# A change to a kernel

A Trainium2 kernel in Tile for eight cores. Each change is traced through the code before it is run; then its result is given, and at the end why.

## The inputs

From the reference program:

~~~python
D_MODEL = 2048
BATCH = 1
SEQ = 1024
DEPTH = 1
PLE_DIM = 256
ATTN_WIDTH = D_MODEL // 2
POOL_WIDTH = D_MODEL - ATTN_WIDTH
HEAD_DIM = 64
N_HEADS = ATTN_WIDTH // HEAD_DIM
N_KV_HEADS = max(1, N_HEADS // 8)
KV_GROUP = N_HEADS // N_KV_HEADS
WINDOW = 128
BLOCK = WINDOW
POOL_WINDOWS = (2, 4, 8, 16)
N_POOL_GROUPS = len(POOL_WINDOWS)
POOL_GROUP_DIM = POOL_WIDTH // N_POOL_GROUPS
REL_BUCKETS = 32
REL_MAX_DIST = 128
LN_EPS = 1e-5
DEEPNORM_ALPHA = (2.0 * DEPTH) ** 0.25
DEEPNORM_BETA = (8.0 * DEPTH) ** -0.25
Q_COLS = N_HEADS * HEAD_DIM
KV_COLS = N_KV_HEADS * HEAD_DIM
SPLIT_SIZES = (Q_COLS, KV_COLS, KV_COLS, ATTN_WIDTH, POOL_WIDTH, POOL_WIDTH)
SPLIT_POINTS = tuple(int(c) for c in np.cumsum(SPLIT_SIZES)[:-1])
IN_COLS = int(sum(SPLIT_SIZES))
kernel_name = "hymba_swa_sink_pool_deepnorm"
_drawn_inputs = setup_float32
def setup_float32(seed: int = 0) -> dict:
    key = jax.random.key(0)
    ks = jax.random.split(key, 14)
    f32 = jnp.float32
    x = jax.random.normal(ks[0], (BATCH, SEQ, D_MODEL), f32)
    p = jax.random.normal(ks[1], (DEPTH, BATCH, SEQ, PLE_DIM), f32)
    w_in = jax.random.normal(ks[2], (DEPTH, D_MODEL, IN_COLS), f32) * D_MODEL ** -0.5
    b_in = jax.random.normal(ks[3], (DEPTH, IN_COLS), f32) * 0.02
    w_out = jax.random.normal(ks[4], (DEPTH, D_MODEL, D_MODEL), f32) * (D_MODEL ** -0.5 * DEEPNORM_BETA)
    attn_sinks = jax.random.normal(ks[5], (DEPTH, N_HEADS), f32) * 0.5
    rel_bias = jax.random.normal(ks[6], (REL_BUCKETS, N_HEADS), f32) * 0.1
    w_pool = jax.random.normal(ks[7], (DEPTH, N_POOL_GROUPS, POOL_GROUP_DIM, POOL_GROUP_DIM), f32) * POOL_GROUP_DIM ** -0.5
    pool_scale = 1.0 + 0.1 * jax.random.normal(ks[8], (DEPTH, POOL_WIDTH), f32)
    w_ple = jax.random.normal(ks[9], (DEPTH, PLE_DIM, D_MODEL), f32) * PLE_DIM ** -0.5
    w_gate_ple = jax.random.normal(ks[10], (DEPTH, D_MODEL, D_MODEL), f32) * D_MODEL ** -0.5
    ln_gain = 1.0 + 0.02 * jax.random.normal(ks[11], (DEPTH, D_MODEL), f32)
    ln_bias = 0.02 * jax.random.normal(ks[12], (DEPTH, D_MODEL), f32)
    return {"x": x, "p": p, "w_in": w_in, "b_in": b_in, "w_out": w_out,
            "attn_sinks": attn_sinks, "rel_bias": rel_bias, "w_pool": w_pool,
            "pool_scale": pool_scale, "w_ple": w_ple, "w_gate_ple": w_gate_ple,
            "ln_gain": ln_gain, "ln_bias": ln_bias}
def setup_float32(seed=0):
    import zlib
    import numpy as np
    out = dict(_drawn_inputs(seed))
    spreads = {}
    factors = {'b_in': 8.0,
     'attn_sinks': 61.315,
     'rel_bias': 26.333,
     'pool_scale': 3.58,
     'ln_gain': 8.44,
     'ln_bias': 8.442}
    for name, (base, spread) in spreads.items():
        noise = np.random.default_rng([zlib.crc32(name.encode()), seed]).standard_normal(out[name].shape)
        drawn = base * np.exp(spread * noise) if base else spread * noise
        out[name] = __import__('jax').numpy.asarray(drawn.astype(out[name].dtype))
    for name, factor in factors.items():
        out[name] = (out[name] * factor).astype(out[name].dtype)
    return out
def setup_inputs():
    return {k: jnp.asarray(v).astype(jnp.bfloat16) for k, v in setup_float32(0).items()}
~~~

## The kernel

This version passes the check below.

~~~python
import numpy as np
import ml_dtypes
import concourse.bass as bass
import concourse.mybir as mybir
from concourse.libnrt import (
    PhysicalAddress,
    get_dma_mask_from_physical,
    logical_to_physical_core_id,
)
from concourse.kernels.custom_comms.operand import DstId, remote_transfer
BF = mybir.dt.bfloat16
F32 = mybir.dt.float32
ACT = mybir.ActivationFunctionType
ALU = mybir.AluOpType
AX = mybir.AxisListType
ALPHA = float(2.0**0.25)
NEG = -1e30
COL4 = ("core_b", "hbm")
OQ, OKV, OG, OU, OP = 0, 1024, 1280, 2304, 3328
C_ID, C_J, C_A, C_A0, C_AP, C_AH, C_PEN, C_W = 0, 128, 256, 384, 512, 528, 544, 545
def input_shard_spec():
    return {
        "x": (None, "core_a", None),
        "p": (None, None, "core_a", None),
        "w_out": (None, None, COL4),
        "w_gate_ple": (None, None, COL4),
        "w_ple": (None, None, COL4),
        "ln_gain": (None, COL4),
        "ln_bias": (None, COL4),
        "attn_sinks": (None, COL4),
        "rel_bias": (None, COL4),
        "w_pool": (None, COL4, None, None),
        "pool_scale": (None, COL4),
    }
def _constants():
    tab = np.zeros((8, 128, C_W), np.float32)
    t = np.arange(128)
    for pid in range(8):
        r, c = divmod(pid, 4)
        w = 2 ** (c + 1)
        lag = t[None, :] - t[:, None]
        inside = (lag >= 0) & (lag < w)
        eye = np.eye(128)
        main = inside / w - eye
        first = inside / np.minimum(t + 1, w)[None, :] - eye
        lagp = lag + 128
        prev = ((lagp >= 0) & (lagp < w)) / w
        tab[pid, :, C_ID : C_ID + 128] = eye
        tab[pid, :, C_J : C_J + 128] = eye[::-1]
        tab[pid, :, C_A : C_A + 128] = main
        tab[pid, :, C_A0 : C_A0 + 128] = first if r == 0 else main
        tab[pid, :, C_AP : C_AP + 16] = prev[:, :16]
        tab[pid, :, C_AH : C_AH + 16] = prev[:, :16] * (r == 1)
        tab[pid, :, C_PEN] = NEG if r == 0 else 0.0
    return tab.astype(ml_dtypes.bfloat16)
def _onehot():
    j = np.arange(384)
    d = 255 - j
    ok = (d >= 0) & (d < 128)
    df = np.maximum(d, 1).astype(np.float32)
    large = 16 + (np.log(df / np.float32(16)) / np.float32(np.log(8.0)) * np.float32(16)).astype(np.int32)
    b = np.where(d < 16, np.maximum(d, 0), np.minimum(large, 31))
    oh = np.zeros((33, 384), np.float32)
    oh[np.where(ok, b, 32), j] = 1.0
    return oh.astype(ml_dtypes.bfloat16)
def _routes(arm, targets):
    src = int(arm) % 128
    first = arm.logical - arm.logical % 8
    free, per, res = 0xFFFF, 16 // len(targets), []
    for t in targets:
        phys = logical_to_physical_core_id(first + t, arm.node_id_4, trn_type="TRN2")
        ok = get_dma_mask_from_physical(src, phys) & free
        mask = sum(1 << e for e in [e for e in range(16) if ok >> e & 1][:per])
        free &= ~mask
        pa = PhysicalAddress.from_phys(phys)
        res.append((t, DstId(rid=pa.rid, pnc=pa.pnc), mask))
    return res
def kernel(tc, ins, outs):
    nc = tc.nc
    out = outs[0]
    PE, V, S, G, SP = nc.tensor, nc.vector, nc.scalar, nc.gpsimd, nc.sync
    pid = nc.partition_id()
    c4 = pid % 4
    r2 = pid // 4
    hk = c4 // 2
    sp_pid = SP.partition_id()
    x, p, w_in, b_in = ins["x"], ins["p"], ins["w_in"], ins["b_in"]
    cst_d = nc.inline_tensor(_constants(), name="core_tables")
    id_d = nc.inline_tensor(np.eye(128).astype(ml_dtypes.bfloat16), name="identity")
    oh_d = nc.inline_tensor(_onehot(), name="bucket_onehot")
    l_d = nc.dram_tensor("hankel_lines", [4, 384], BF)
    with (
        tc.sbuf_pool(name="sb", bufs=1) as sb,
        tc.sbuf_pool(name="wk", bufs=2) as wk,
        tc.psum_pool(name="ps", bufs=1) as ps,
    ):
        def acc(name="acc"):
            return ps.tile([128, 512], F32, name=name, tag="acc", bufs=4)
        def tp(name="tp"):
            return ps.tile([128, 1024], BF, name=name, tag="tp", bufs=2)
        kv_all = sb.tile([128, 9, 256], BF, name="kv_all")
        uh_all = sb.tile([128, 8, 256], BF, name="uh_all")
        bT = sb.tile([128, 8, 512], BF, name="bT")
        aT = [sb.tile([128, 8, 256], BF, name=f"aT{h}") for h in range(2)]
        st_all = [sb.tile([128, 8, 12 if i == 3 else 6], F32, name=f"st_all{i}") for i in range(4)]
        obuf = [sb.tile([128, 2, 4, 512], BF, name=f"obuf{i}") for i in range(4)]
        shared = [kv_all[:, 1:9, :], uh_all[96:128], bT[:]] + [t[:] for t in aT + st_all + obuf]
        with (
            tc.collective(replica_groups=[list(range(8))], shared_outs=shared, sems=24) as cc,
            tc.manual_schedule(),
        ):
            s_kv, s_uh, s_b, s_a0, s_a1 = cc.sems[:5]
            s_a = [s_a0, s_a1]
            s_st = cc.sems[5:9]
            s_o = [cc.sems[9:14], cc.sems[14:19]]
            s_l = cc.sems[19:24]
            ident_t = sb.tile([128, 128], BF, name="ident")
            ident = ident_t[:]
            S.dma_start(out=ident, in_=id_d[:, :])
            wz = sb.tile([128, 512], BF, name="wz", tag="t1")
            V.memset(wz[:], 0.0)
            warm = acc("warm")
            for _ in range(5):
                PE.matmul(warm[:], lhsT=wz[:, 0:128], rhs=wz[:], start=True, stop=True)
            xn = sb.tile([128, 4, 2048], BF, name="xn", tag="big")
            wkv = sb.tile([128, 16, 256], BF, name="wkv", tag="w1")
            wu = sb.tile([128, 16, 256], BF, name="wu", tag="w2")
            wgp = sb.tile([128, 16, 256], BF, name="wgp")
            wq = sb.tile([128, 16, 256], BF, name="wq")
            wg = sb.tile([128, 16, 256], BF, name="wg")
            xv = x[0].rearrange("(i p) d -> p i d", p=128)
            wv = w_in[0].rearrange("(k p) n -> p k n", p=128)
            def ld_w(eng, t, col, k0, k1):
                eng.dma_start(out=t[:, k0:k1, :], in_=wv[:, k0:k1, col])
            def ld_x(a0, a1):
                SP.dma_start(out=xn[:, :, a0:a1], in_=xv[:, :, a0:a1])
            ucol = bass.ds(c4 * 256 + OU, 256)
            ld_x(0, 256)
            ld_x(256, 512)
            ld_w(SP, wu, ucol, 0, 4)
            ld_x(512, 1024)
            ld_w(SP, wu, ucol, 4, 8)
            ld_x(1024, 1536)
            ld_w(SP, wu, ucol, 8, 12)
            ld_x(1536, 2048)
            ld_w(SP, wkv, bass.ds(OKV, 256), 0, 8)
            ld_w(SP, wkv, bass.ds(OKV, 256), 8, 16)
            ld_w(SP, wu, ucol, 12, 16)
            cst = sb.tile([128, C_W], BF, name="cst")
            SP.dma_start(out=cst[:], in_=cst_d[bass.ds(pid, 1)].rearrange("o p f -> (o p) f"))
            cols = sb.tile([128, 8], BF, name="cols")
            for n, off in ((0, OQ), (2, OG), (4, OP)):
                SP.dma_start(
                    out=cols[:, n : n + 2],
                    in_=b_in[0, bass.ds(c4 * 256 + off, 256)].rearrange("(j p) -> p j", p=128),
                )
            SP.dma_start(out=cols[:, 6:8], in_=ins["pool_scale"][0].rearrange("(j p) -> p j", p=128))
            sink = sb.tile([128, 4], BF, name="sink")
            SP.dma_start(out=sink[:], in_=ins["attn_sinks"][0:1, :].broadcast_to([128, 4]))
            for k in (0, 8):
                ld_w(SP, wq, bass.ds(c4 * 256 + OQ, 256), k, k + 8)
            oh = sb.tile([33, 384], BF, name="oh")
            G.dma_start(out=oh[:], in_=oh_d[:, :])
            relb = sb.tile([33, 4], BF, name="relb")
            V.memset(relb[32:33, :], NEG)
            G.dma_start(out=relb[0:32, :], in_=ins["rel_bias"][:, :])
            kvb = sb.tile([128, 256], BF, name="kvb")
            G.dma_start(out=kvb[:], in_=b_in[0:1, OKV : OKV + 256].broadcast_to([128, 256]))
            V.memset(kv_all[:, 0, :], 0.0)
            mhalf = sb.tile([128, 1], F32, name="mhalf")
            V.memset(mhalf[:], -0.5)
            xT = sb.tile([128, 16, 512], BF, name="xT")
            xTo = sb.tile([128, 16, 128], BF, name="xTo", tag="t4")
            up = [acc("up0"), acc("up1")]
            def xpose(g):
                t = tp("xtp")
                for kk in range(2):
                    kd = 2 * g + kk
                    for i in range(4):
                        o = kk * 512 + i * 128
                        PE.transpose(t[:, o : o + 128], xn[:, i, kd * 128 : (kd + 1) * 128], ident)
                dst = xT[:, 2 * g : 2 * g + 2, :]
                src = t[:].rearrange("p (k t) -> p k t", k=2)
                if g % 2 == 0:
                    V.tensor_copy(out=dst, in_=src)
                else:
                    S.copy(out=dst, in_=src)
                G.tensor_copy(out=xTo[:, 2 * g : 2 * g + 2, :], in_=xT[:, 2 * g : 2 * g + 2, bass.ds(c4 * 128, 128)])
            def umm(g):
                for k in (2 * g, 2 * g + 1):
                    for i in range(4):
                        PE.matmul(
                            up[i // 2][:, (i % 2) * 256 : (i % 2) * 256 + 256],
                            lhsT=xT[:, k, i * 128 : (i + 1) * 128],
                            rhs=wu[:, k, :],
                            start=k == 0 and i % 2 == 0,
                            stop=k == 15,
                            skip_group_check=True,
                        )
            for g in range(8):
                xpose(g)
                if g > 0:
                    umm(g - 1)
                if g == 5:
                    lp = acc("lp")
                    PE.matmul(lp[0:4, 0:384], lhsT=relb[:], rhs=oh[:], start=True, stop=True)
                    ls = sb.tile([4, 384], BF, name="ls")
                    V.tensor_copy(out=ls[:], in_=lp[0:4, 0:384])
                    SP.dma_start(out=l_d[:, :], in_=ls[:])
                    hank = sb.tile([128, 4, 256], BF, name="hank", tag="t2")
                    l_ap = l_d[:, :]
                    SP.dma_start(
                        out=hank[:],
                        in_=bass.AP(tensor=l_ap.tensor, offset=l_ap.offset, ap=[[1, 128], [384, 4], [1, 256]]),
                    )
            kvp = acc("kvp")
            for k in range(16):
                PE.matmul(kvp[:, 0:256], lhsT=xTo[:, k, :], rhs=wkv[:, k, :], start=k == 0, stop=k == 15)
            kvo = sb.tile([128, 256], BF, name="kvo")
            V.tensor_add(out=kvo[:], in0=kvp[:, 0:256], in1=kvb[:])
            inc = cc.remote_dma_broadcast_einops(
                kv_all[:, 1:9, :], kvo[:], remote_sem=s_kv, repeat="R p f -> S p R f"
            )
            cc.wait_inc(s_kv, inc, acquire=[kv_all[:, 1:9, :]])
            umm(7)
            u = sb.tile([128, 4, 256], BF, name="u")
            for h2 in (1, 0):
                S.copy(out=u[:, 2 * h2 : 2 * h2 + 2, :], in_=up[h2][:].rearrange("p (i n) -> p i n", i=2))
            inc = cc.remote_dma_broadcast_einops(
                uh_all[96:128], u[96:128, 3, :], remote_sem=s_uh, repeat="R p f -> S p R f"
            )
            cc.wait_inc(s_uh, inc, acquire=[uh_all[96:128]])
            gain = sb.tile([128, 512], BF, name="gain")
            G.dma_start(out=gain[:], in_=ins["ln_gain"][0:1, :].broadcast_to([128, 512]))
            lnb = sb.tile([128, 512], BF, name="lnb", tag="t1")
            G.dma_start(out=lnb[:], in_=ins["ln_bias"][0:1, :].broadcast_to([128, 512]))
            for k in (0, 8):
                ld_w(SP, wg, bass.ds(c4 * 256 + OG, 256), k, k + 8)
            wpool = sb.tile([128, 2, 256], BF, name="wpool")
            SP.dma_start(out=wpool[:], in_=ins["w_pool"][0, 0].rearrange("(k p) n -> p k n", p=128))
            for k in (0, 8):
                ld_w(SP, wgp, bass.ds(c4 * 256 + OP, 256), k, k + 8)
            wgate = sb.tile([128, 16, 512], BF, name="wgate", tag="big")
            woutb = sb.tile([128, 8, 512], BF, name="woutb", tag="w1")
            wouta = sb.tile([128, 8, 512], BF, name="wouta", tag="w2")
            wple = sb.tile([128, 2, 512], BF, name="wple")
            xr = sb.tile([128, 4, 512], BF, name="xr", tag="t4")
            wgv = ins["w_gate_ple"][0].rearrange("(k p) n -> p k n", p=128)
            wov = ins["w_out"][0].rearrange("(k p) n -> p k n", p=128)
            SP.dma_start(out=wple[:], in_=ins["w_ple"][0].rearrange("(k p) n -> p k n", p=128))
            pn = sb.tile([128, 4, 256], BF, name="pn", tag="t2")
            SP.dma_start(out=pn[:], in_=p[0, 0].rearrange("(i p) d -> p i d", p=128))
            SP.dma_start(out=xr[:], in_=xv[:, :, bass.ds(c4 * 512, 512)])
            for k in (0, 8):
                SP.dma_start(out=wgate[:, k : k + 8, :], in_=wgv[:, k : k + 8, :])
            SP.dma_start(out=woutb[:], in_=wov[:, 8:16, :])
            SP.dma_start(out=wouta[:], in_=wov[:, 0:8, :])
            colf = sb.tile([128, 8], F32, name="colf")
            V.tensor_copy(out=colf[:], in_=cols[:])
            hcol = sb.tile([128, 8], F32, name="hcol")
            V.tensor_scalar_mul(out=hcol[:], in0=cols[:], scalar1=0.5)
            sinkf = sb.tile([128, 4], F32, name="sinkf")
            V.tensor_copy(out=sinkf[:], in_=sink[:])
            def proj(w, j, name):
                a = acc(name)
                for k in range(16):
                    PE.matmul(a[:], lhsT=w[:, k, j * 128 : (j + 1) * 128], rhs=xT[:, k, :], start=k == 0, stop=k == 15)
                return a
            def silu_a(a, n):
                th = wk.tile([128, 512], BF, name="th")
                S.activation(out=th[:], in_=a[:], func=ACT.Tanh, bias=hcol[:, n : n + 1], scale=0.5)
                hb = wk.tile([128, 512], F32, name="hb", tag="f512", bufs=3)
                S.activation(out=hb[:], in_=a[:], func=ACT.Identity, bias=hcol[:, n : n + 1], scale=0.5)
                return th, hb
            def silu_b(th, hb, dst):
                V.scalar_tensor_tensor(out=dst, in0=th[:], scalar=1.0, in1=hb[:], op0=ALU.add, op1=ALU.mult)
            qT = sb.tile([128, 2, 512], BF, name="qT")
            def qproj(j):
                a = proj(wq, j, "q")
                V.tensor_scalar(
                    out=qT[:, j, :], in0=a[:], scalar1=colf[:, j : j + 1], scalar2=0.125, op0=ALU.add, op1=ALU.mult
                )
            ksel = sb.tile([128, 5, 2, 64], BF, name="ksel")
            vsel = sb.tile([128, 5, 64], BF, name="vsel")
            for d in range(2):
                V.tensor_copy(out=ksel[:, :, d, :], in_=kv_all[:, bass.ds(r2 * 4, 5), bass.ds(hk * 64, 64)])
            V.tensor_copy(out=vsel[:], in_=kv_all[:, bass.ds(r2 * 4, 5), bass.ds(hk * 64 + 128, 64)])
            qproj(0)
            kT = sb.tile([128, 640], BF, name="kT")
            t = tp("ktp")
            for j in range(5):
                PE.transpose(t[:, j * 128 : (j + 1) * 128], ksel[:, j].rearrange("p a d -> p (a d)"), ident)
            V.tensor_copy(out=kT[:], in_=t[:, 0:640])
            bias = sb.tile([128, 4, 256], BF, name="bias")
            bias0 = sb.tile([128, 4, 256], BF, name="bias0")
            for h2 in range(2):
                bp = acc("bp")
                PE.matmul(
                    bp[:], lhsT=cst[:, C_J : C_J + 128], rhs=hank[:, 2 * h2 : 2 * h2 + 2, :], start=True, stop=True
                )
                V.tensor_copy(out=bias[:, 2 * h2 : 2 * h2 + 2, :], in_=bp[:].rearrange("p (h k) -> p h k", h=2))
            V.tensor_copy(out=bias0[:, :, 128:256], in_=bias[:, :, 128:256])
            V.tensor_scalar(
                out=bias0[:, :, 0:128], in0=bias[:, :, 0:128], scalar1=cst[:, C_PEN : C_PEN + 1], scalar2=None, op0=ALU.add
            )
            uh = sb.tile([128, 256], BF, name="uh")
            V.memset(uh[:], 0.0)
            V.tensor_copy(out=uh[96:128, :], in_=uh_all[96:128, bass.ds(c4, 1), :].rearrange("p o f -> p (o f)"))
            qproj(1)
            sg = sb.tile([128, 2, 512], BF, name="sg")
            sgp = sb.tile([128, 2, 512], BF, name="sgp")
            ao = [sb.tile([128, 2, 256], BF, name=f"ao{h}") for h in range(2)]
            prs = {}
            pTs = {}
            def scores(i):
                bb = bias0 if i == 0 else bias
                sc = [ps.tile([128, 2, 256], F32, name="sc", tag="sc", bufs=2) for _ in range(2)]
                for h in range(4):
                    lo = (h % 2) * 64
                    PE.matmul(
                        sc[h % 2][:, h // 2, :],
                        lhsT=qT[lo : lo + 64, h // 2, i * 128 : (i + 1) * 128],
                        rhs=kT[lo : lo + 64, i * 128 : i * 128 + 256],
                        start=True,
                        stop=True,
                    )
                ss = wk.tile([128, 4, 256], F32, name="ss")
                mx = wk.tile([128, 4], F32, name="mx")
                for h in range(4):
                    V.tensor_tensor_reduce(
                        out=ss[:, h, :],
                        in0=sc[h % 2][:, h // 2, :],
                        in1=bb[:, h, :],
                        scale=1.0,
                        scalar=sinkf[:, h : h + 1],
                        op0=ALU.add,
                        op1=ALU.max,
                        accum_out=mx[:, h : h + 1],
                    )
                prs[i] = ss, mx
            def softmax(i):
                ss, mx = prs[i]
                nm = wk.tile([128, 4], F32, name="nm")
                V.tensor_scalar_mul(out=nm[:], in0=mx[:], scalar1=-1.0)
                es = wk.tile([128, 4], F32, name="es")
                V.tensor_sub(out=es[:], in0=sinkf[:], in1=mx[:])
                den = wk.tile([128, 4], F32, name="den")
                pr = wk.tile([128, 4, 256], BF, name="pr")
                for h in range(4):
                    S.activation(
                        out=pr[:, h, :], in_=ss[:, h, :], func=ACT.Exp, bias=nm[:, h : h + 1], accum_out=den[:, h : h + 1]
                    )
                S.activation(out=es[:], in_=es[:], func=ACT.Exp)
                prs[i] = (pr, den, es)
            def normal(i):
                pr, den, es = prs[i]
                V.tensor_add(out=den[:], in0=den[:], in1=es[:])
                rd = wk.tile([128, 4], F32, name="rd")
                V.reciprocal(out=rd[:], in_=den[:])
                for h in range(4):
                    V.tensor_scalar(
                        out=pr[:, h, :], in0=pr[:, h, :], scalar1=rd[:, h : h + 1], scalar2=None, op0=ALU.mult
                    )
            def step(i, w, j, n, dst, before=()):
                a = proj(w, j, "g")
                for f in before:
                    f()
                scores(i)
                t = silu_a(a, n)
                softmax(i)
                silu_b(*t, dst)
                normal(i)
            def transp(i):
                pr = prs[i][0]
                t = tp("ptp")
                for h in range(4):
                    for kk in range(2):
                        o = (h * 2 + kk) * 128
                        PE.transpose(t[:, o : o + 128], pr[:, h, kk * 128 : (kk + 1) * 128], ident)
                pT = wk.tile([128, 4, 2, 128], BF, name="pT")
                S.copy(out=pT[:], in_=t[:].rearrange("p (h k q) -> p h k q", h=4, k=2))
                pTs[i] = pT
            def pv(i):
                pT = pTs[i]
                av = acc("av")
                for h in range(4):
                    lo = (h % 2) * 64
                    for kk in range(2):
                        PE.matmul(
                            av[lo : lo + 64, (h // 2) * 128 : (h // 2) * 128 + 128],
                            lhsT=vsel[:, i + kk, :],
                            rhs=pT[:, h, kk, :],
                            start=kk == 0,
                            stop=kk == 1,
                        )
                V.tensor_tensor(
                    out=ao[i // 2][:, :, (i % 2) * 128 : (i % 2) * 128 + 128],
                    in0=av[:, 0:256].rearrange("p (j q) -> p j q", j=2),
                    in1=sg[:, :, i * 128 : (i + 1) * 128],
                    op=ALU.mult,
                )
            def gather(src, dst, sem):
                for arm in tc.SwitchCoreId([mybir.EngineType.Pool], n=256):
                    rk = arm.logical % 8
                    c = rk % 4
                    cc.remote_dma_fused(
                        [
                            remote_transfer(
                                dst_ids=[d],
                                dma_engine_mask=m,
                                remote_sem=sem.sem,
                                src=src[:],
                                dst=dst[:, 2 * c : 2 * c + 2, :],
                            )
                            for _, d, m in _routes(arm, range(rk - c, rk - c + 4))
                        ]
                    )
                cc.wait_inc(sem, 16, acquire=[dst[:]])
            res = sb.tile([128, 4, 512], F32, name="res")
            def gate(i):
                ts = slice(i * 128, (i + 1) * 128)
                gp_ = acc("gate")
                for k in range(16):
                    PE.matmul(gp_[:], lhsT=xT[:, k, ts], rhs=wgate[:, k, :], start=k == 0, stop=k == 15)
                pp = acc("ple")
                for k in range(2):
                    PE.matmul(pp[:], lhsT=pT2[:, k, ts], rhs=wple[:, k, :], start=k == 0, stop=k == 1)
                th = wk.tile([128, 512], F32, name="gth", tag="f512", bufs=3)
                S.activation(out=th[:], in_=gp_[:], func=ACT.Tanh, scale=0.5)
                V.scalar_tensor_tensor(out=th[:], in0=th[:], scalar=1.0, in1=pp[:], op0=ALU.add, op1=ALU.mult)
                V.scalar_tensor_tensor(out=res[:, i, :], in0=xr[:, i, :], scalar=ALPHA, in1=th[:], op0=ALU.mult, op1=ALU.add)
            step(0, wg, 0, 2, sg[:, 0, :])
            step(1, wg, 1, 3, sg[:, 1, :])
            pT2 = sb.tile([128, 2, 512], BF, name="pT2")
            t = tp("petp")
            for k in range(2):
                for i in range(4):
                    o = (k * 4 + i) * 128
                    PE.transpose(t[:, o : o + 128], pn[:, i, k * 128 : (k + 1) * 128], ident)
            S.mul(out=pT2[:], in_=t[:].rearrange("p (k t) -> p k t", k=2), mul=0.5)
            step(2, wgp, 0, 4, sgp[:, 0, :], [lambda: transp(0)])
            step(3, wgp, 1, 5, sgp[:, 1, :], [lambda: pv(0), lambda: transp(1)])
            diff = sb.tile([128, 2, 512], BF, name="diff")
            for ch in range(2):
                dp = acc("dp")
                cs = slice(ch * 128, ch * 128 + 128)
                for i in range(4):
                    o = i * 128
                    am = C_A0 if i == 0 else C_A
                    PE.matmul(dp[:, o : o + 128], lhsT=u[:, i, cs], rhs=cst[:, am : am + 128], start=True, stop=False)
                    ex = uh[:, cs] if i == 0 else u[:, i - 1, cs]
                    ea = C_AH if i == 0 else C_AP
                    PE.matmul(dp[:, o : o + 16], lhsT=ex, rhs=cst[:, ea : ea + 16], start=False, stop=True)
                V.tensor_copy(out=diff[:, ch, :], in_=dp[:])
            gate(0)
            pv(1)
            gather(ao[0], aT[0], s_a[0])
            transp(2)
            bo = sb.tile([128, 2, 512], BF, name="bo")
            for j in range(2):
                mp = acc("mp")
                for ch in range(2):
                    PE.matmul(
                        mp[:], lhsT=wpool[:, ch, j * 128 : (j + 1) * 128], rhs=diff[:, ch, :], start=ch == 0, stop=ch == 1
                    )
                V.scalar_tensor_tensor(
                    out=bo[:, j, :], in0=mp[:], scalar=colf[:, 6 + j : 7 + j], in1=sgp[:, j, :], op0=ALU.mult, op1=ALU.mult
                )
            gather(bo, bT, s_b)
            gate(1)
            pv(2)
            transp(3)
            gate(2)
            pv(3)
            gather(ao[1], aT[1], s_a[1])
            ys = {}
            def outproj(i):
                halves = 2 if i == 3 else 1
                w = 512 // halves
                y = wk.tile([128, 512], F32, name="y")
                st = wk.tile([128, halves * 6], F32, name=f"st{halves}")
                for h in range(halves):
                    c = slice(h * w, h * w + w)
                    op_ = acc("op")
                    for k in range(8):
                        PE.matmul(
                            op_[:, 0:w], lhsT=bT[:, k, i * 128 : (i + 1) * 128], rhs=woutb[:, k, c], start=k == 0, stop=False
                        )
                    for k in range(8):
                        PE.matmul(
                            op_[:, 0:w],
                            lhsT=aT[i // 2][:, k, (i % 2) * 128 : (i % 2) * 128 + 128],
                            rhs=wouta[:, k, c],
                            start=False,
                            stop=k == 7,
                        )
                    V.tensor_add(out=y[:, c], in0=op_[:, 0:w], in1=res[:, i, c])
                    V.bn_stats(out=st[:, h * 6 : h * 6 + 6], in_=y[:, c])
                inc = cc.remote_dma_broadcast_einops(
                    st_all[i][:], st[:], remote_sem=s_st[i], repeat="R p f -> S p R f"
                )
                cc.wait_inc(s_st[i], inc, acquire=[st_all[i][:]])
                ys[i] = y
            zs = {}
            def norm_a(i):
                y = ys[i]
                n = 12 if i == 3 else 6
                sts = wk.tile([128, 4, n], F32, name=f"sts{n}")
                V.tensor_copy(out=sts[:], in_=st_all[i][:, bass.ds(r2 * 4, 4), :])
                mv = wk.tile([128, 2], F32, name="mv")
                V.bn_aggr(out=mv[:], in_=sts[:].rearrange("p c s -> p (c s)"))
                ve = wk.tile([128, 1], F32, name="ve")
                V.tensor_scalar_add(out=ve[:], in0=mv[:, 1:2], scalar1=1e-5)
                rs = wk.tile([128, 1], F32, name="rs")
                G.tensor_tensor(out=rs[:], in0=ve[:], in1=mhalf[:], op=ALU.pow)
                z = wk.tile([128, 512], F32, name="z", tag="f512", bufs=3)
                for c in parts(i):
                    V.scalar_tensor_tensor(
                        out=z[:, c], in0=y[:, c], scalar=mv[:, 0:1], in1=gain[:, c], op0=ALU.subtract, op1=ALU.mult
                    )
                zs[i] = (z, rs)
            def parts(i):
                return [slice(0, 256), slice(256, 512)] if i == 3 else [slice(0, 512)]
            def norm_b(i):
                z, rs = zs[i]
                for n, c in enumerate(parts(i)):
                    o = obuf[i][:, 0, 0, c]
                    V.scalar_tensor_tensor(out=o, in0=z[:, c], scalar=rs[:], in1=lnb[:, c], op0=ALU.mult, op1=ALU.add)
                    for arm in tc.SwitchCoreId([mybir.EngineType.Pool], n=256):
                        rk = arm.logical % 8
                        if rk == 0:
                            cc.wait_inc(s_o[0][i + n], 3 * 16, acquire=[obuf[i][:, 0, 1:4, c]])
                            cc.wait_inc(s_o[1][i + n], 4 * 8, acquire=[obuf[i][:, 1, :, c]])
                            continue
                        ((_, d, m),) = _routes(arm, [0])
                        cc.remote_dma_fused(
                            [
                                remote_transfer(
                                    dst_ids=[d],
                                    dma_engine_mask=m,
                                    remote_sem=s_o[rk // 4][i + n].sem,
                                    src=o,
                                    dst=obuf[i][:, rk // 4, rk % 4, c],
                                )
                            ],
                            local_sem=s_l[i + n],
                        )
                        cc.wait_inc(s_l[i + n], bin(m).count("1"), acquire_for_writing=[o])
            ov = out[0].rearrange("(r i p) d -> i r p d", r=2, p=128)
            def store(i, r, eng, rank):
                with tc.If(rank == 0):
                    for c in parts(i):
                        eng.dma_start(
                            out=ov[i, r].rearrange("p (c d) -> p c d", c=4)[:, :, c], in_=obuf[i][:, r, :, c]
                        )
            def norm(i):
                norm_a(i)
                norm_b(i)
            outproj(0)
            norm(0)
            store(0, 0, SP, sp_pid)
            store(0, 1, SP, sp_pid)
            outproj(1)
            outproj(2)
            norm(1)
            store(1, 0, SP, sp_pid)
            store(1, 1, SP, sp_pid)
            norm(2)
            gate(3)
            outproj(3)
            store(2, 0, SP, sp_pid)
            store(2, 1, SP, sp_pid)
            norm(3)
            store(3, 0, SP, sp_pid)
            store(3, 1, S, pid)
~~~

## The check

Each version is built for the chip and then run in the instruction-level simulator with its race detector on. The run must end, and the outputs must be finite and agree with the reference within bounds. A version can fail by a data race, a semaphore race, a deadlock, NaN or inf, wrong values, a read of memory that it has not written, or a refusal by the build. The simulator fills memory that was never written with NaN and refuses most reads of bytes that still belong to an earlier tile. Tile gives a tile its slot at its first write; tiles of one tag take their slots in the order in which the code first writes them, while other ready work may be reordered; a deadlock over slots is found when the kernel is built.

## Change 1, to the kernel above

~~~diff
--- before.py
+++ after.py
@@ -63,10 +63,10 @@
     oh = np.zeros((33, 384), np.float32)
     oh[np.where(ok, b, 32), j] = 1.0
     return oh.astype(ml_dtypes.bfloat16)
-def _routes(arm, targets):
+def _routes(arm, targets, most=16):
     src = int(arm) % 128
     first = arm.logical - arm.logical % 8
-    free, per, res = 0xFFFF, 16 // len(targets), []
+    free, per, res = 0xFFFF, min(most, 16 // len(targets)), []
     for t in targets:
         phys = logical_to_physical_core_id(first + t, arm.node_id_4, trn_type="TRN2")
         ok = get_dma_mask_from_physical(src, phys) & free
@@ -104,7 +104,9 @@
         aT = [sb.tile([128, 8, 256], BF, name=f"aT{h}") for h in range(2)]
         st_all = [sb.tile([128, 8, 12 if i == 3 else 6], F32, name=f"st_all{i}") for i in range(4)]
         obuf = [sb.tile([128, 2, 4, 512], BF, name=f"obuf{i}") for i in range(4)]
-        shared = [kv_all[:, 1:9, :], uh_all[96:128], bT[:]] + [t[:] for t in aT + st_all + obuf]
+        spare = sb.tile([128, 6, 2], BF, name="spare")
+        V.memset(spare[:], 0.0)
+        shared = [spare[:, 1:6, :], kv_all[:, 1:9, :], uh_all[96:128], bT[:]] + [t[:] for t in aT + st_all + obuf]
         with (
             tc.collective(replica_groups=[list(range(8))], shared_outs=shared, sems=24) as cc,
             tc.manual_schedule(),
@@ -474,6 +476,7 @@
             pv(3)
             gather(ao[1], aT[1], s_a[1])
             ys = {}
+            stats_done = {}
             def outproj(i):
                 halves = 2 if i == 3 else 1
                 w = 512 // halves
@@ -495,7 +498,7 @@
                             stop=k == 7,
                         )
                     V.tensor_add(out=y[:, c], in0=op_[:, 0:w], in1=res[:, i, c])
-                    V.bn_stats(out=st[:, h * 6 : h * 6 + 6], in_=y[:, c])
+                    stats_done[i] = V.bn_stats(out=st[:, h * 6 : h * 6 + 6], in_=y[:, c])
                 inc = cc.remote_dma_broadcast_einops(
                     st_all[i][:], st[:], remote_sem=s_st[i], repeat="R p f -> S p R f"
                 )
@@ -523,36 +526,42 @@
                 return [slice(0, 256), slice(256, 512)] if i == 3 else [slice(0, 512)]
             def norm_b(i):
                 z, rs = zs[i]
-                for n, c in enumerate(parts(i)):
-                    o = obuf[i][:, 0, 0, c]
+                srcs = [obuf[i][:, 0, 0, c] for c in parts(i)]
+                for c, o in zip(parts(i), srcs):
                     V.scalar_tensor_tensor(out=o, in0=z[:, c], scalar=rs[:], in1=lnb[:, c], op0=ALU.mult, op1=ALU.add)
-                    for arm in tc.SwitchCoreId([mybir.EngineType.Pool], n=256):
-                        rk = arm.logical % 8
-                        if rk == 0:
-                            cc.wait_inc(s_o[0][i + n], 3 * 16, acquire=[obuf[i][:, 0, 1:4, c]])
-                            cc.wait_inc(s_o[1][i + n], 4 * 8, acquire=[obuf[i][:, 1, :, c]])
-                            continue
-                        ((_, d, m),) = _routes(arm, [0])
+                for arm in tc.SwitchCoreId([mybir.EngineType.Pool], n=256):
+                    rk = arm.logical % 8
+                    ((_, d, m),) = _routes(arm, [0], 8)
+                    for n, (c, o) in enumerate(zip(parts(i), srcs)):
                         cc.remote_dma_fused(
                             [
                                 remote_transfer(
                                     dst_ids=[d],
                                     dma_engine_mask=m,
                                     remote_sem=s_o[rk // 4][i + n].sem,
-                                    src=o,
-                                    dst=obuf[i][:, rk // 4, rk % 4, c],
+                                    src=o if rk else spare[:, 0, :],
+                                    dst=obuf[i][:, rk // 4, rk % 4, c] if rk else spare[:, 1 + i + n, :],
                                 )
                             ],
                             local_sem=s_l[i + n],
                         )
-                        cc.wait_inc(s_l[i + n], bin(m).count("1"), acquire_for_writing=[o])
+                        if rk == 0:
+                            cc.wait_inc(s_o[0][i + n], 4 * 8, acquire=[obuf[i][:, 0, 1:4, c]])
+                            cc.wait_inc(s_o[1][i + n], 4 * 8, acquire=[obuf[i][:, 1, :, c]])
             ov = out[0].rearrange("(r i p) d -> i r p d", r=2, p=128)
-            def store(i, r, eng, rank):
+            def store(i, r, eng, rank, after=None):
                 with tc.If(rank == 0):
                     for c in parts(i):
-                        eng.dma_start(
+                        ins_ = eng.dma_start(
                             out=ov[i, r].rearrange("p (c d) -> p c d", c=4)[:, :, c], in_=obuf[i][:, r, :, c]
                         )
+                        if after is not None:
+                            tc.add_manual_dep(
+                                ins_.ins,
+                                after.ins.name,
+                                mybir.DependencyInfo(mybir.DependencyClass.Sync, mybir.DependencyReason.DATA),
+                                reason="the last statistics go first",
+                            )
             def norm(i):
                 norm_a(i)
                 norm_b(i)
@@ -561,15 +570,17 @@
             store(0, 0, SP, sp_pid)
             store(0, 1, SP, sp_pid)
             outproj(1)
-            outproj(2)
             norm(1)
             store(1, 0, SP, sp_pid)
             store(1, 1, SP, sp_pid)
+            outproj(2)
             norm(2)
             gate(3)
             outproj(3)
-            store(2, 0, SP, sp_pid)
-            store(2, 1, SP, sp_pid)
+            store(2, 0, SP, sp_pid, stats_done[3])
+            store(2, 1, SP, sp_pid, stats_done[3])
             norm(3)
             store(3, 0, SP, sp_pid)
             store(3, 1, S, pid)
+            for n in range(5):
+                cc.wait_inc(s_l[n], 8, acquire_for_writing=[obuf[min(n, 3)][:, 0, 0, :]], block_collective=True)
~~~

### Trace

1. The hunks, in order.
   - `_routes` gains `most=16`, which caps `per`.
   - A new tile `spare` [128, 6, 2] BF is memset by VectorE, and `spare[:, 1:6, :]` joins `shared`.
   - `stats_done` keeps the instruction that `V.bn_stats` returns.
   - `norm_b` writes every part first, then opens one Pool switch. Every rank sends on at most 8 engines. Rank 0 sends `spare[:, 0, :]` to `spare[:, 1 + i + n, :]`. The wait on `s_o[0]` becomes `4 * 8`, and the per-send `s_l` wait goes.
   - `store` takes `after` and adds a manual dependency.
   - `outproj(2)` moves behind the stores of block 1. The stores of block 2 take `stats_done[3]`. Five `s_l` waits end the program.

2. Do the old callers of `_routes` still get the same masks? `gather` passes four targets: `min(16, 16 // 4)` = 4 engines each. Four sources give 4 × 4 = 16, the value `gather` waits for. Nothing changes there.

3. How many increments reach rank 0 on `s_o`? The call `_routes(arm, [0], 8)` gives `per` = `min(8, 16)` = 8.
   - The old wait `3 * 16` shows that ranks 1 to 3 had 16 engines allowed to rank 0, so the cap leaves 8 each.
   - The old wait `4 * 8` shows that ranks 4 to 7 had 8 each, and they keep 8.
   - Rank 0 to itself is new. `gather` already routes a rank to itself, but proves only 4 engines. The mask function's body is left out; the 16 bits for the same group's neighbours make at least 8 plausible for the core itself, though no printed line fixes it.
   - With 8, `s_o[0][k]` receives 8 from each of ranks 0, 1, 2 and 3, making 32, and `s_o[1][k]` receives 32 from ranks 4 to 7. Both waits are for `4 * 8`.

   Each threshold equals the whole sum, so no subset of senders can meet it.

4. Are the semaphore indices distinct? The sends use `i + n`: blocks 0, 1 and 2 use 0, 1 and 2, and block 3 uses 3 and 4. `s_o[0]`, `s_o[1]` and `s_l` hold five each (`cc.sems[9:14]`, `[14:19]`, `[19:24]`), 24 in all. Each is used by one send per core and one wait, and no value is reused.

5. Are rank 0's spare bytes written before they are read? `V.memset(spare[:], 0.0)` covers all six slots, so the source slot 0 is zero rather than NaN. The send reads `spare[:, 0, :]`, so it is ordered behind that memset. The same memset is the only earlier writer of slots 1 to 5, so the incoming bytes follow it too.
   Destinations are 1, 2, 3 and then 4, 5. All lie inside `spare[:, 1:6, :]` and none repeats. Source and destination have the same shape [128, 2] and never overlap. Only rank 0's own arm names them, so no other core writes there.

6. Can a source be overwritten now that its completion wait is gone from the arm? The source is `obuf[i][:, 0, 0, c]`, a tile of a `bufs=1` pool under its own name.
   - For block 3, both halves are written before the first send, in separate columns 0:256 and 256:512.
   - No later line writes either half. On ranks other than 0 nothing arrives in their own `obuf`, because every target is rank 0.
   - The final loop waits `s_l[n]` for 8: `n` = 0, 1, 2 pair with `obuf[0..2]`, and 3 and 4 with `obuf[3]`.

   Every core sends with `local_sem=s_l[i + n]` on 8 engines, rank 0 included, so each wait is met exactly once, before the collective ends. Rank 0's source is `spare` although the acquire names `obuf`; nothing writes `spare` after the memset, so that mismatch exposes no byte.

7. Does rank 0 read complete data in `store`? Row 0 slot 0 comes from its own VectorE write in `norm_b`. Slots 1:4 are acquired by the `s_o[0]` wait and all of row 1 by the `s_o[1]` wait, per column part. The Trainium skill, on DMA, states that a DMA's completion increment on an engine lands after that engine's data. With the sum of all engines awaited, every byte has landed.

8. Could rank 0's Pool wait form a cycle across cores? After `norm(1)`'s send, rank 0 waits for seven other cores.
   - Their `norm_a(1)` needs `st_all[1]` from all cores. Rank 0 issued its statistics in `outproj(1)`, ahead of this wait.
   - Block 2 now follows: statistics, then the output send, with the same shape.
   - In block 3, rank 0 sends part 0, waits, sends part 1 and waits; the others send both parts without waiting for rank 0's output.

   No peer needs anything that rank 0 issues after its wait before it can send what that wait counts, so the graph runs forward only.

9. Does the moved `outproj(2)` break slots? `y` has two buffers: y0, y1, y2 and y3 take slots 0, 1, 0 and 1. y0 is last read in `norm_a(0)` and y1 in `norm_a(1)`, both now before y2 is needed. Tag `f512` has three: z0, z1, z2, gate 3's `gth`, z3. Each is consumed at once by `norm_b` or `gate`. `st_all`, `aT` and `obuf` have no rotation. The new order is looser than the old.

10. Is the manual dependency forward? `from_inst` is the store and the named instruction is the VectorE `bn_stats` of `outproj(3)`, second half. `outproj(3)` is traced before `store(2, ...)`, and nothing in it needs those stores. SP then has only the stores of block 3's first half-rank behind it. Taken as "the store depends on the statistic", no cycle arises. `stats_done[3]` exists by then, assigned on both trips of `h`.

11. Space. The `shared` tiles take 58816 bytes per partition; the other `sb` tiles about 121398; `wk` about 29584. With 24 bytes of `spare` the sum is about 209822, against about 208 KiB usable by the Trainium skill's SBUF page. About 3100 bytes remain, more than small-tile padding to 32 bytes would need. PSUM use is untouched.

12. Weighing. The riskiest new access is rank 0's self-send. Its bytes are closed by `V.memset(spare[:], 0.0)`, and its count by 8 engines per sender against `4 * 8`. What remains open is the self-route's width and the builder's handling of the added edge inside `tc.If`; neither shows a fault in the printed lines. The forecast is that the version passes.

Verdict before the run: it passes the check (chance of passing: 83 in 100).

### Result

The version passed the check.

## Why change 1 passed

A near version failed with a data race:

~~~text
concourse.bass_interp.WorkerRaceCondition: Worker process crashed during simulation: 1 (exit code 1)
Worker 1 raised bass_rust.RaceCondition: Multi-core race on spare_125: prior op issued by core 0, current op issued by core 0 (detected on core 0)
WRITE(spare_125) without proper synchronization with prior op WRITE(spare_125) that updates collective_9_88 to 8, but this WRITE only waited on collective_9_88 >= 0.
[cut]
~~~

From that version to this one:

~~~diff
--- before.py
+++ after.py
@@ -105,7 +105,7 @@
         st_all = [sb.tile([128, 8, 12 if i == 3 else 6], F32, name=f"st_all{i}") for i in range(4)]
         obuf = [sb.tile([128, 2, 4, 512], BF, name=f"obuf{i}") for i in range(4)]
-        spare = sb.tile([128, 2, 2], BF, name="spare")
+        spare = sb.tile([128, 6, 2], BF, name="spare")
         V.memset(spare[:], 0.0)
-        shared = [spare[:, 1, :], kv_all[:, 1:9, :], uh_all[96:128], bT[:]] + [t[:] for t in aT + st_all + obuf]
+        shared = [spare[:, 1:6, :], kv_all[:, 1:9, :], uh_all[96:128], bT[:]] + [t[:] for t in aT + st_all + obuf]
         with (
             tc.collective(replica_groups=[list(range(8))], shared_outs=shared, sems=24) as cc,
@@ -541,5 +541,5 @@
                                     remote_sem=s_o[rk // 4][i + n].sem,
                                     src=o if rk else spare[:, 0, :],
-                                    dst=obuf[i][:, rk // 4, rk % 4, c] if rk else spare[:, 1, :],
+                                    dst=obuf[i][:, rk // 4, rk % 4, c] if rk else spare[:, 1 + i + n, :],
                                 )
                             ],
~~~

The change has rank 0 send itself a dummy, five times in all: blocks 0 to 2 once, block 3 twice. The place to break was the landing area. `dst=... spare[:, 1 + i + n, :]` gives slots 1, 2, 3, 4 and 5, each written by one send after the `V.memset`, so no two sends share bytes.

The near version sent all five to `spare[:, 1, :]`. Its message names two writes of `spare_125`, both issued by core 0. The earlier one takes `collective_9_88` to 8, and the later one had waited only for >= 0. That earlier write is likely block 0's self-send, since `s_o[0]` begins at `cc.sems[9]`.

The `cc.wait_inc` lines between the sends do not order the self-sends. By the settled facts from the tools' source, such a call executes nothing and holds no engine by default; later accesses to the buffers in `acquire=` wait, and those are `obuf` slices. Nor is issue order completion order: the Trainium skill's DMA page says that two DMAs, even through the same engine, are not ordered and that the completion semaphore is what orders them. The rule deciding the case comes from the message, the tools' source and that page: separate slots remove the need for a wait.

On a chip. No chip run of this version is shown, and a pass in the simulator leaves that open.

The trace in hindsight. Step 5 decided it: "none repeats".

Step 8 is false: "rank 0 sends part 0, waits, sends part 1 and waits". Without `block_collective=True`, `cc.wait_inc` holds no engine, so both sends may be in flight together. Its "After `norm(1)`'s send, rank 0 waits for seven other cores" fails likewise; its finding of no cycle stands.

Step 6 is false: "nothing writes `spare` after the memset". Rank 0's five self-sends write slots 1 to 5; only slot 0, the source, stays untouched.

The counts hold: 4 × 8 = 32 on each `s_o` semaphore, and 209822 bytes recounted.

Step 3 rested on the left-out mask function; the 8 in the near message and the pass support a self-route of 8 engines. The pass also settles the dependency inside `tc.If`, step 12's other doubt.

To carry over. When a change adds repeated sends whose destination exists only to absorb data, check that each send lands in bytes of its own, or that a `cc.wait_inc` with `block_collective=True` on the earlier send's count separates them; a `cc.wait_inc` without it, whose `acquire=` names only buffers that the sends do not touch, does not.
